# Second-block pre-MLP operand build (post_mix) redistributed between Vector and Pool engines, with a reordered Vector attention step and a shorter TensorE warm-up

A Trainium2 kernel in raw Bass, reviewed for correctness before it was run.

## The reference

~~~python
import jax, jax.numpy as jnp
from jax import lax
import numpy as np
import math
D_MODEL = 2048
BATCH = 1
SEQ = 256
DEPTH = 1
POOL_WIDTH = D_MODEL // 2
POOL_WINDOWS = (2, 4, 8, 16)
POOL_GROUP = POOL_WIDTH // len(POOL_WINDOWS)
LRU_WIDTH = D_MODEL // 2
LRU_HEADS = 8
LRU_HEAD_DIM = LRU_WIDTH // LRU_HEADS
CONV_WIDTH = 4
LRU_C = 8.0
MIX_WIDTH = POOL_WIDTH + LRU_WIDTH
IN_PROJ_WIDTH = POOL_WIDTH + 2 * LRU_WIDTH
PEER_HEADS = 8
PEER_N_KEYS = 128
PEER_N_EXPERTS = PEER_N_KEYS * PEER_N_KEYS
PEER_D_KEY = 256
PEER_HALF = PEER_D_KEY // 2
PEER_TOPK = 16
PEER_CHUNK = 128
EPS = 1e-6
def rmsnorm(x, g):
    xf = x.astype(jnp.float32)
    y = xf * lax.rsqrt(jnp.mean(xf * xf, axis=-1, keepdims=True) + EPS)
    return (y * g.astype(jnp.float32)).astype(x.dtype)
def pool_mixer(u, pool_w, pool_b, pool_scale):
    B, S, _ = u.shape
    uf = u.astype(jnp.float32).reshape(B, S, len(POOL_WINDOWS), POOL_GROUP)
    csum = jnp.cumsum(uf, axis=1)
    pos = jnp.arange(1, S + 1, dtype=jnp.float32)[None, :, None]
    outs = []
    for g, w in enumerate(POOL_WINDOWS):
        c = csum[:, :, g]
        c_prev = jnp.pad(c, ((0, 0), (w, 0), (0, 0)))[:, :S]
        mean = (c - c_prev) / jnp.minimum(pos, float(w))
        outs.append(mean - uf[:, :, g])
    d = jnp.stack(outs, axis=2).astype(u.dtype)
    y = jnp.einsum('bsgi,gij->bsgj', d, pool_w) + pool_b
    return y.reshape(B, S, POOL_WIDTH) * pool_scale
def _lru_combine(left, right):
    a1, b1 = left
    a2, b2 = right
    return a1 * a2, a2 * b1 + b2
def rg_lru_mixer(xb, gate, conv_w, conv_b, gate_a_w, gate_a_b, gate_x_w, gate_x_b, lru_lambda):
    B, S, _ = xb.shape
    xp = jnp.pad(xb, ((0, 0), (CONV_WIDTH - 1, 0), (0, 0)))
    xc = conv_b + xp[:, 0:S] * conv_w[0]
    for k in range(1, CONV_WIDTH):
        xc = xc + xp[:, k:k + S] * conv_w[k]
    xh = xc.reshape(B, S, LRU_HEADS, LRU_HEAD_DIM)
    r = jax.nn.sigmoid(jnp.einsum('bshi,hij->bshj', xh, gate_a_w) + gate_a_b).reshape(B, S, LRU_WIDTH)
    i = jax.nn.sigmoid(jnp.einsum('bshi,hij->bshj', xh, gate_x_w) + gate_x_b).reshape(B, S, LRU_WIDTH)
    log_a = (LRU_C * r.astype(jnp.float32)) * jax.nn.log_sigmoid(lru_lambda.astype(jnp.float32))
    a = jnp.exp(log_a)
    mult = jnp.sqrt(-jnp.expm1(2.0 * log_a))
    b = mult * (i * xc).astype(jnp.float32)
    _, h = lax.associative_scan(_lru_combine, (a, b), axis=1)
    return h.astype(xb.dtype) * jax.nn.gelu(gate)
def peer_ffn(z, peer_wq, keys1, keys2, peer_u, peer_v):
    B, S, D = z.shape
    zt = z.reshape(-1, PEER_CHUNK, D)
    k1 = keys1.astype(jnp.float32)
    k2 = keys2.astype(jnp.float32)
    def chunk(zc):
        q = (zc @ peer_wq).astype(jnp.float32).reshape(PEER_CHUNK, PEER_HEADS, 2, PEER_HALF)
        s1 = jnp.einsum('chd,hkd->chk', q[:, :, 0], k1)
        s2 = jnp.einsum('chd,hkd->chk', q[:, :, 1], k2)
        v1, i1 = lax.top_k(s1, PEER_TOPK)
        v2, i2 = lax.top_k(s2, PEER_TOPK)
        cand = (v1[..., :, None] + v2[..., None, :]).reshape(PEER_CHUNK, PEER_HEADS, PEER_TOPK * PEER_TOPK)
        cand_idx = (i1[..., :, None] * PEER_N_KEYS + i2[..., None, :]).reshape(PEER_CHUNK, PEER_HEADS, PEER_TOPK * PEER_TOPK)
        top_s, top_pos = lax.top_k(cand, PEER_TOPK)
        expert = jnp.take_along_axis(cand_idx, top_pos, axis=-1)
        gate = jax.nn.softmax(top_s, axis=-1)
        u = jnp.take(peer_u, expert, axis=0)
        act = jax.nn.gelu(jnp.einsum('chkd,cd->chk', u, zc))
        v = jnp.take(peer_v, expert, axis=0)
        w = (gate * act.astype(jnp.float32)).astype(zc.dtype)
        return jnp.einsum('chk,chkd->cd', w, v).astype(zc.dtype)
    return lax.map(chunk, zt).reshape(B, S, D)
def first_inputs(seed: int = 0) -> dict:
    key = jax.random.key(seed)
    ks = jax.random.split(key, 24)
    L = DEPTH
    f32 = jnp.float32
    def nrm(k, shape, scale):
        return jax.random.normal(k, shape, f32) * scale
    a0 = jax.random.uniform(ks[12], (L, LRU_WIDTH), f32, 0.9, 0.999) ** (1.0 / LRU_C)
    lru_lambda = jnp.log(a0) - jnp.log1p(-a0)
    return {
        "x": nrm(ks[0], (BATCH, SEQ, D_MODEL), 1.0),
        "norm1_g": 1.0 + nrm(ks[1], (L, D_MODEL), 0.02),
        "w_in": nrm(ks[2], (L, D_MODEL, IN_PROJ_WIDTH), D_MODEL ** -0.5),
        "pool_w": nrm(ks[3], (L, len(POOL_WINDOWS), POOL_GROUP, POOL_GROUP), POOL_GROUP ** -0.5),
        "pool_b": nrm(ks[4], (L, len(POOL_WINDOWS), POOL_GROUP), 0.01),
        "pool_scale": 1.0 + nrm(ks[5], (L, POOL_WIDTH), 0.02),
        "conv_w": nrm(ks[6], (L, CONV_WIDTH, LRU_WIDTH), CONV_WIDTH ** -0.5),
        "conv_b": nrm(ks[7], (L, LRU_WIDTH), 0.01),
        "gate_a_w": nrm(ks[8], (L, LRU_HEADS, LRU_HEAD_DIM, LRU_HEAD_DIM), LRU_HEAD_DIM ** -0.5),
        "gate_a_b": nrm(ks[9], (L, LRU_HEADS, LRU_HEAD_DIM), 0.01),
        "gate_x_w": nrm(ks[10], (L, LRU_HEADS, LRU_HEAD_DIM, LRU_HEAD_DIM), LRU_HEAD_DIM ** -0.5),
        "gate_x_b": nrm(ks[11], (L, LRU_HEADS, LRU_HEAD_DIM), 0.01),
        "lru_lambda": lru_lambda,
        "w_out": nrm(ks[13], (L, MIX_WIDTH, D_MODEL), MIX_WIDTH ** -0.5),
        "norm2_g": 1.0 + nrm(ks[14], (L, D_MODEL), 0.02),
        "peer_wq": nrm(ks[15], (L, D_MODEL, PEER_HEADS * PEER_D_KEY), D_MODEL ** -0.5),
        "peer_keys1": nrm(ks[16], (L, PEER_HEADS, PEER_N_KEYS, PEER_HALF), PEER_HALF ** -0.5),
        "peer_keys2": nrm(ks[17], (L, PEER_HEADS, PEER_N_KEYS, PEER_HALF), PEER_HALF ** -0.5),
        "peer_u": nrm(ks[18], (L, PEER_N_EXPERTS, D_MODEL), D_MODEL ** -0.5),
        "peer_v": nrm(ks[19], (L, PEER_N_EXPERTS, D_MODEL), PEER_HEADS ** -0.5),
        "norm_f_g": 1.0 + nrm(ks[20], (D_MODEL,), 0.02),
    }
def first_block(x, norm1_g, w_in, pool_w, pool_b, pool_scale, conv_w, conv_b, gate_a_w, gate_a_b,
              gate_x_w, gate_x_b, lru_lambda, w_out, norm2_g, peer_wq, peer_keys1, peer_keys2,
              peer_u, peer_v, norm_f_g):
    h = x
    for l in range(DEPTH):
        z = rmsnorm(h, norm1_g[l])
        proj = z @ w_in[l]
        u_pool = proj[..., :POOL_WIDTH]
        x_lru = proj[..., POOL_WIDTH:POOL_WIDTH + LRU_WIDTH]
        g_lru = proj[..., POOL_WIDTH + LRU_WIDTH:]
        y_pool = pool_mixer(u_pool, pool_w[l], pool_b[l], pool_scale[l])
        y_lru = rg_lru_mixer(x_lru, g_lru, conv_w[l], conv_b[l], gate_a_w[l], gate_a_b[l],
                             gate_x_w[l], gate_x_b[l], lru_lambda[l])
        y = jnp.concatenate([y_pool, y_lru], axis=-1)
        h = h + y @ w_out[l]
        h = h + peer_ffn(rmsnorm(h, norm2_g[l]), peer_wq[l], peer_keys1[l], peer_keys2[l],
                         peer_u[l], peer_v[l])
    return rmsnorm(h, norm_f_g)
CHUNK = 64
Q_BLOCK = 128
SB_HEADS = 8
SB_HEAD_DIM = 128
D_SB = SB_HEADS * SB_HEAD_DIM
D_CONV = D_MODEL // 2
CONV_WIDTH_2 = 31
D_FF = 4 * D_MODEL
IN_SPLITS = (D_SB, D_SB, D_SB, D_CONV, D_CONV, D_MODEL, D_MODEL)
D_IN = sum(IN_SPLITS)
def rmsnorm_2(x, g):
    xf = x.astype(jnp.float32)
    y = xf * lax.rsqrt(jnp.mean(xf * xf, axis=-1, keepdims=True) + EPS)
    return (y * g.astype(jnp.float32)).astype(x.dtype)
def layernorm(x, g, b):
    xf = x.astype(jnp.float32)
    mu = jnp.mean(xf, axis=-1, keepdims=True)
    var = jnp.mean(jnp.square(xf - mu), axis=-1, keepdims=True)
    y = (xf - mu) * lax.rsqrt(var + EPS)
    return (y * g.astype(jnp.float32) + b.astype(jnp.float32)).astype(x.dtype)
def stick_breaking_attention(q, k, v):
    b, s, h, dh = q.shape
    scale = 1.0 / math.sqrt(dh)
    outs = []
    for i in range(s // Q_BLOCK):
        t0, t1 = i * Q_BLOCK, (i + 1) * Q_BLOCK
        qb = q[:, t0:t1]
        kb = k[:, :t1]
        vb = v[:, :t1]
        z = jnp.einsum('bqhd,bkhd->bhqk', qb, kb).astype(jnp.float32) * scale
        tq = t0 + jnp.arange(Q_BLOCK)[:, None]
        sk = jnp.arange(t1)[None, :]
        mask = sk < tq
        log_1m = jnp.where(mask, jax.nn.log_sigmoid(-z), 0.0)
        suffix = lax.cumsum(log_1m, axis=3, reverse=True) - log_1m
        a = jnp.where(mask, jnp.exp(jax.nn.log_sigmoid(z) + suffix), 0.0)
        outs.append(jnp.einsum('bhqk,bkhd->bqhd', a.astype(vb.dtype), vb))
    return jnp.concatenate(outs, axis=1)
def causal_depthwise_conv(u, w, bias):
    c = u.shape[-1]
    y = lax.conv_general_dilated(
        u, w.reshape(CONV_WIDTH_2, 1, c).astype(u.dtype),
        window_strides=(1,), padding=[(CONV_WIDTH_2 - 1, 0)],
        dimension_numbers=('NWC', 'WIO', 'NWC'), feature_group_count=c)
    return y + bias
def second_inputs(seed: int = 0) -> dict:
    key = jax.random.key(seed)
    ks = jax.random.split(key, 17)
    L = DEPTH
    nrm = lambda k, shape, fan_in: jax.random.normal(k, shape, jnp.float32) * (fan_in ** -0.5)
    gain = lambda k, shape: 1.0 + 0.02 * jax.random.normal(k, shape, jnp.float32)
    small = lambda k, shape: 0.02 * jax.random.normal(k, shape, jnp.float32)
    return {
        "x": jax.random.normal(ks[0], (BATCH, SEQ, D_MODEL), jnp.float32),
        "g_pre_mix": gain(ks[1], (L, D_MODEL)),
        "w_in": nrm(ks[2], (L, D_MODEL, D_IN), D_MODEL),
        "b_in": small(ks[3], (L, D_IN)),
        "w_dw": nrm(ks[4], (L, CONV_WIDTH_2, D_CONV), CONV_WIDTH_2),
        "b_dw": small(ks[5], (L, D_CONV)),
        "g_conv_ln": gain(ks[6], (L, D_CONV)),
        "b_conv_ln": small(ks[7], (L, D_CONV)),
        "w_sb_out": nrm(ks[8], (L, D_SB, D_MODEL), D_SB),
        "w_conv_out": nrm(ks[9], (L, D_CONV, D_MODEL), D_CONV),
        "w_o": nrm(ks[10], (L, D_MODEL, D_MODEL), D_MODEL),
        "g_post_mix": gain(ks[11], (L, D_MODEL)),
        "g_pre_mlp": gain(ks[12], (L, D_MODEL)),
        "w_up": nrm(ks[13], (L, D_MODEL, D_FF), D_MODEL),
        "w_down": nrm(ks[14], (L, D_FF, D_MODEL), D_FF),
        "g_post_mlp": gain(ks[15], (L, D_MODEL)),
    }
def second_block(x, g_pre_mix, w_in, b_in, w_dw, b_dw, g_conv_ln, b_conv_ln,
              w_sb_out, w_conv_out, w_o, g_post_mix, g_pre_mlp, w_up, w_down,
              g_post_mlp):
    b, s, _ = x.shape
    offs = np.cumsum(IN_SPLITS)[:-1].tolist()
    for l in range(DEPTH):
        h = rmsnorm_2(x, g_pre_mix[l])
        proj = jnp.einsum('bsd,de->bse', h, w_in[l]) + b_in[l]
        q, k, v, glu_a, glu_b, gate_sb, gate_cv = jnp.split(proj, offs, axis=-1)
        hd = (b, s, SB_HEADS, SB_HEAD_DIM)
        o_sb = stick_breaking_attention(q.reshape(hd), k.reshape(hd), v.reshape(hd))
        o_sb = jnp.einsum('bse,ed->bsd', o_sb.reshape(b, s, D_SB), w_sb_out[l])
        u = glu_a * jax.nn.sigmoid(glu_b)
        u = causal_depthwise_conv(u, w_dw[l], b_dw[l])
        u = jax.nn.silu(layernorm(u, g_conv_ln[l], b_conv_ln[l]))
        o_cv = jnp.einsum('bsc,cd->bsd', u, w_conv_out[l])
        merged = jax.nn.sigmoid(gate_sb) * o_sb + jax.nn.sigmoid(gate_cv) * o_cv
        y = jnp.einsum('bsd,de->bse', merged, w_o[l])
        x = x + rmsnorm_2(y, g_post_mix[l])
        h = rmsnorm_2(x, g_pre_mlp[l])
        f = jnp.square(jax.nn.relu(jnp.einsum('bsd,df->bsf', h, w_up[l])))
        f = jnp.einsum('bsf,fd->bsd', f, w_down[l])
        x = x + rmsnorm_2(f, g_post_mlp[l])
    return x
def setup_inputs(seed=0):
    out = dict(first_inputs(seed))
    for name, value in second_inputs(seed + 1).items():
        if name != "x":
            out[name + "_2"] = value
    return out
def reference(
    x, norm1_g, w_in, pool_w, pool_b, pool_scale, conv_w, conv_b, gate_a_w, gate_a_b, gate_x_w,
    gate_x_b, lru_lambda, w_out, norm2_g, peer_wq, peer_keys1, peer_keys2, peer_u, peer_v,
    norm_f_g, g_pre_mix_2, w_in_2, b_in_2, w_dw_2, b_dw_2, g_conv_ln_2, b_conv_ln_2, w_sb_out_2,
    w_conv_out_2, w_o_2, g_post_mix_2, g_pre_mlp_2, w_up_2, w_down_2, g_post_mlp_2,
):
    x = first_block(
        x, norm1_g, w_in, pool_w, pool_b, pool_scale, conv_w, conv_b, gate_a_w, gate_a_b,
        gate_x_w, gate_x_b, lru_lambda, w_out, norm2_g, peer_wq, peer_keys1, peer_keys2, peer_u,
        peer_v, norm_f_g,
    )
    return second_block(
        x, g_pre_mix_2, w_in_2, b_in_2, w_dw_2, b_dw_2, g_conv_ln_2, b_conv_ln_2, w_sb_out_2,
        w_conv_out_2, w_o_2, g_post_mix_2, g_pre_mlp_2, w_up_2, w_down_2, g_post_mlp_2,
    )
_drawn_inputs = setup_inputs
def setup_inputs(seed=0):
    import zlib
    import numpy as np
    out = dict(_drawn_inputs(seed))
    spreads = {}
    factors = {'pool_b': 3.428,
     'gate_a_b': 22.026,
     'gate_x_b': 21.4,
     'g_pre_mix_2': 3.081,
     'g_conv_ln_2': 46.533,
     'b_conv_ln_2': 44.447,
     'g_post_mix_2': 10.321,
     'g_pre_mlp_2': 32.573,
     'g_post_mlp_2': 62.31,
     'b_in_2': 4.02,
     'b_dw_2': 5.443}
    for name, (base, spread) in spreads.items():
        noise = np.random.default_rng([zlib.crc32(name.encode()), seed]).standard_normal(out[name].shape)
        drawn = base * np.exp(spread * noise) if base else spread * noise
        out[name] = __import__('jax').numpy.asarray(drawn.astype(out[name].dtype))
    for name, factor in factors.items():
        out[name] = (out[name] * factor).astype(out[name].dtype)
    return out
~~~

## The kernel before

This version passed the check below.

Parts that the change does not touch are left out, as marked.

~~~python
from contextlib import ExitStack
import concourse.bass as bass
from concourse import mybir
from concourse.alu_op_type import AluOpType as ALU
F32 = mybir.dt.float32
F32R = mybir.dt.float32r
BF16 = mybir.dt.bfloat16
U32 = mybir.dt.uint32
ACT = mybir.ActivationFunctionType
AX = mybir.AxisListType
T = 256
NRAW = 8
NW = 7
HALF = 8 * 128
TAPS = 31
COLS = [("g1", 16), ("pool_b", 8), ("pool_scale", 8), ("conv_w", 32), ("conv_b", 8), ("gab", 8), ("gxb", 8),
        ("lam", 8), ("g2", 16), ("gf", 16), ("gpm", 16), ("b_in", 72), ("w_dw", 8 * TAPS), ("b_dw", 8),
        ("gcl", 8), ("bcl", 8), ("gpost", 16), ("gpmlp", 16), ("gpostmlp", 16), ("eps", 1), ("eps16", 1)]
COL0 = {}
NCOL = 0
for _n, _c in COLS:
    COL0[_n] = NCOL
    NCOL += _c
CI, CTRI, CONE, CIOTA, CRC, CEND = 0, 128, 256, 384, 512, 576
N = 544
LX, PL, GT, OT, WQ = 0, 8, 16, 24, 40
KEPT = 8
UB = [56 + 16 * c for c in range(KEPT)] + [56 + 32 * c for c in range(KEPT, 8)]
VB = [56 + 16 * KEPT + 16 * c for c in range(KEPT)] + [b + 16 for b in UB[KEPT:]]
F0, SG, MG, YO = 312, 352, 384, 400
M0 = 416
UPB = [M0 + 32 * c for c in range(4)]
DNB = [M0 + 16 + 32 * c for c in range(4)]
GROUPS = {LX: 3, F0: 2, M0: 3}
INSIDE = [g + n for g, c in GROUPS.items() for n in range(1, c)]
OUT_ORDER = (6, 7, 4, 5, 2, 3, 0, 1)
POOL_G = (3, 2, 1, 0)
# ... lines 38 to 65 left out
STAGE = [stage_of(u) for u in range(N)]
HALVES = []
for _u in range(N):
    if _u in GROUPS:
        HALVES += [(_u + _n, _p) for _p in range(2) for _n in range(GROUPS[_u])]
    elif _u not in INSIDE:
        HALVES += [(_u, 0), (_u, 1)]
NH = len(HALVES)
POS = [[0, 0] for _ in range(N)]
for _h, (_u, _p) in enumerate(HALVES):
    POS[_u][_p] = _h
BANK = [u + max(0, min(u, YO) - MG) - max(0, min(u, F0) - VB[0]) for u in range(N + 1)]
SCALE_V = list(range(OT)) + list(range(UB[0], VB[0])) + list(range(F0, MG))
SCALED = []
_n = [0, 0]
for _u in range(N):
    _n[_u in SCALE_V] += STAGE[_u][0] in ("lx", "pl", "gt", "wq", "u", "gb", "ga", "qkv", "sg")
    SCALED.append(_n[_u in SCALE_V])
TSQ = []
_n = 0
for _u in range(N):
    TSQ.append(_n)
    _n += {"gt": 1, "ot": 1, "wq": 1, "u": 1, "gb": 1, "ga": 1, "qkv": 1, "sg": 1, "mg": 2, "up": 1}.get(STAGE[_u][0], 0)
    if _u == F0 - 1:
        NORM_TS = _n
        _n += 1
MIX = ((0, 1), (1, 2), (2, 4), (4, 6), (6, 8), (8, 10), (10, 12), (12, 14), (14, 16))
MIX_POOL = (4, 7)
MIX_DVE = [n for n in range(len(MIX)) if n not in MIX_POOL]
MIX_OF = [n for n, (a, b) in enumerate(MIX) for _ in range(a, b)]
def evacuated_at(u):
    held = {0: 4, 1: 4, 2: 4, 3: 5, WQ: WQ + 2, F0: F0 + 3, F0 + 1: F0 + 3, M0: M0 + 3, M0 + 1: M0 + 3, M0 + 2: M0 + 4}
    return [w for w in range(max(0, u - 3), min(u, N)) if held.get(w, w + 1) == u and STAGE[w][0] != "v"]
def split_ahead(u):
    return [h for h in ((6,) if u == 0 else (2 * u + 5, 2 * u + 6)) if h < NH]
NARROW = (M0 - 1, N - 1)
PHASED = [19, OT + 1, MG, YO + 1, M0 + 3, M0 + 5, M0 + 17, M0 + 19] + [
    u for c in range(1, 4) for u in (UPB[c], DNB[c] + 1)]
OUT_E, OUT_D, OUT_P = (0, 1, 2), (3, 4, 5), (6, 7)
OUT_PAIRS = (6, 3, 4, 5, 7)
ROUTE_AT = {61: ((0, 0),), 62: ((1, 0), (2, 0), (3, 0)), 63: ((0, 1), (1, 1)), 64: ((2, 1), (3, 1), (0, 2)),
            65: ((1, 2), (2, 2), (3, 2)), 66: ((0, 3),), 67: ((1, 3), (2, 3), (3, 3))}
INPUT_AT = {9: (0, 1, 2), 11: (3,)}
BETA_AT = {13: (0,), 15: (1,), 17: (2,), 18: (3,)}
SCAN_AT = {16: (0,), 17: (1,), 18: (2, 3), 19: (4, 5), 20: (6, 7)}
GATES_AT = {5: (0, 1), 6: (2,), 7: (3, 4), 8: (5, 6), 9: (7,)}
SPLIT_X = {0: (0,), 3: (1, 2), 7: (3,), 11: (4, 5)}
TAIL_END = [7, 13, 18, 22]
V_LAST = VB[KEPT - 1]
SUMS_AT = {V_LAST + 4 * q + 5 + n: t for q in range(3) for n, t in enumerate(((4 * q, 4 * q + 1), (4 * q + 2,), (4 * q + 3,)))}
def gates_split_at(u):
    if u < VB[0]:
        return (0, range(4)) if u == VB[0] - 1 else None
    if u == VB[0]:
        return 0, range(4, 8)
    c, n = divmod(u - VB[0] + 3, 16)
    return (c, (2 * n, 2 * n + 1)) if n < 4 and 0 < c < KEPT else None
ROUNDS = [(t, h) for h in range(8) for t in range(2)]
TOP_AT, CAND_AT = {}, {}
# ... lines 125 to 132 left out
AT_PE, AT_ACT, AT_DVE = (1, 7, 10), (3, 9, 11), (2, 4, 8)
PAIRED = list(range(F0 + 1, F0 + 5)) + [a + t + 1 for a in AT0 for t in AT_PE] + [SG + 21, SG + 25]
PHASED += [F0 + 5] + [a + t + 2 for a in AT0 for t in (1, 7)] + [AT0[3] + 12, SG + 22, SG + 26]
def attention_at(u, slots):
    return [(a, n) for n, t in enumerate(slots) for a in range(4) if u == AT0[a] + t]
SUM_AT = {SG: (1, 2, 3, 4), SG + 10: (5,), SG + 15: (6,), SG + 19: (7,)}
def silu_at(u):
    n = 2 * (u - SG - 26)
    return (n, n + 1) if 0 <= n < 8 else ()
TAPS_FIVE = range(SG + 4, SG + 9)
DW_READY = {u: sum(w in range(F0 + 1, SG, 5) for v in range(F0, u + 1) for w in evacuated_at(v)) for u in range(F0, MG)}
def build(nc, ins, out):
    ctx = ExitStack()
    with ctx:
        def sb(name, shape, dt=F32):
            return ctx.enter_context(nc.sbuf_tensor(name, shape, dt))
        def ps(name):
            return ctx.enter_context(nc.psum_tensor(name, [128, 512], F32))
        def sem(name):
            return ctx.enter_context(nc.semaphore(name))
        def region(nbytes, name, *layouts):
            out = {}
            for layout in layouts:
                with ExitStack() as c:
                    for n, shape, dt in layout:
                        out[n] = c.enter_context(nc.sbuf_tensor(n, shape, dt))
# ... lines 159 to 163 left out
        ZA = sb("ZA", [128, 16, 512], F32R)
        X = sb("X", [128, 16, T])
# ... lines 166 to 179 left out
        rr = region(32768, "rr_mem",
# ... lines 181 to 191 left out
                    [("rr_pad3", [128, 24, T], F32), ("cd0", [128, 2, 64], F32), ("cd1", [128, 2, 64], F32),
                     ("dg", [128, 4, 256], BF16), ("dgu", [128, 2, 256], U32)],
                    [("U1", [128, 16, T], F32), ("U2", [128, 16, T], F32)],
                    [("SGS", [128, 16, T], F32), ("SGC", [128, 16, T], F32)],
                    [("rr_pad6", [128, 6752], F32),
# ... lines 197 to 209 left out
        GB = [ps(f"G{i}") for i in range(4)]
        MB = [ps(f"M{i}") for i in range(4)]
        scr = nc.dram_tensor("g_scratch", [128 * 128 * T, 1], F32, kind="Internal").ap()
        hscr = nc.dram_tensor("h_scratch", [KEPT - 2, 128, 16 * T], F32, kind="Internal").ap()
        ident, tri, ones, iota = (con[:, c:c + 128] for c in (CI, CTRI, CONE, CIOTA))
        iota16 = con[:, CIOTA:CIOTA + 16]
        ZB, Y, S1, O, CV, A1, Gc = zb["ZB"], ry["Y"], zb["S1"], ry["O"], ry["CV"], rr["A1"], rr["Gc"]
        XC, rg, ig, sqx, U1, U2 = (rr[n] for n in ("XC", "rg", "ig", "sqx", "U1", "U2"))
        XL, UP, upab = [rr["XL0"], rr["XL1"]], [rr["UP0"], rr["UP1"]], [ry["upa"], ry["upb"]]
        Vk, Ik, If, tpf, sm, mr = rr["Vk"], rr["Ik"], rr["If"], rr["tpf"], rr["sm"], [rr["mr0"], rr["mr1"]]
# ... lines 220 to 222 left out
        HB = [Y, A1]
        qkv, VT, neg = zb["qkv"], zb["VT"], zb["neg"]
        zs, sp = [zb["zs0"], zb["zs1"]], [zb["sp0"], zb["sp1"]]
        UC = [rr[f"UC{i}"] for i in range(5)]
        SGS, SGC = rr["SGS"], rr["SGC"]
        def C(name, i=0):
            return col[:, COL0[name] + i:COL0[name] + i + 1]
        def over(r, n):
            return r[:, :].unsqueeze(1).broadcast_to([128, n, T])
        s_raw = [sem(f"s_raw{i}") for i in range(NRAW)]
# ... lines 233 to 242 left out
        s_zxh, s_zx, s_zph, s_zp, s_zgh, s_zg, s_zhh, s_zh, s_zah, s_za = (
            sem(n) for n in ("s_zxh", "s_zx", "s_zph", "s_zp", "s_zgh", "s_zg", "s_zhh", "s_zh", "s_zah", "s_za"))
        s_zih, s_zi, s_zoh, s_zo, s_zch, s_zc, s_zmh, s_zm, s_zrh, s_zr, s_zfh, s_zf = (
            sem(n) for n in ("s_zih", "s_zi", "s_zoh", "s_zo", "s_zch", "s_zc", "s_zmh", "s_zm", "s_zrh", "s_zr", "s_zfh", "s_zf"))
        s_mean, s_root, s_rcp, s_sqr, s_acc = (sem(n) for n in ("s_mean", "s_root", "s_rcp", "s_sqr", "s_acc"))
        s_fo, s_pad, s_gpp, s_sqx, s_fs = (
            sem(n) for n in ("s_fo", "s_pad", "s_gpp", "s_sqx", "s_fs"))
# ... lines 250 to 304 left out
        def low_of(b):
            return b + 1 - sum(BANK[w] < b for w in NARROW)
        def mixed(n):
            a, b = MIX[n]
            if n in MIX_POOL:
# ... lines 310 to 314 left out
        VM = [(MB[0], MB[1]), (GB[0], GB[1]), (GB[2], GB[3]), (MB[2], MB[3])]
# ... lines 316 to 322 left out
        def sync_program(sp_):
# ... lines 324 to 336 left out
            for n in OUT_PAIRS:
                if n in OUT_P:
                    sp_.wait_ge(s_fp, 2 * OUT_P.index(n) + 2)
                else:
                    sp_.wait_ge(s_fd, OUT_D.index(n) + 1)
                sp_.dma_start(out[:, 2 * n:2 * n + 2, :], X[:, 2 * n:2 * n + 2, :]).then_inc(s_out, 16)
            sp_.wait_ge(s_out, 128)
        def tensor_program(pe):
            def operand_ready(u, k):
# ... lines 346 to 348 left out
                elif u == OT and k < 8:
                    pe.wait_ge(s_zp, OUT_ORDER.index(k) + 1)
                elif u == OT:
                    pe.wait_ge(s_zg, k - 7)
# ... lines 353 to 362 left out
                elif u == M0:
                    pe.wait_ge(s_zr, MIX_OF[k] + 1)
                elif u in DNB:
                    pe.wait_ge(s_zf, 16 * c + k + 1)
# ... lines 367 to 373 left out
            def high(u, p, k, G, first):
                w = hi[POS[u][p] % NW][:, k % 8, :]
                Z = weights(u, p)[1]
# ... lines 377 to 393 left out
            def half(u, p):
# ... lines 395 to 397 left out
                if start:
                    bank_free(b)
                ks = list(enumerate(weights(u, p)[2]))
                x = 0
                for step in rhythm(u, p):
# ... lines 403 to 412 left out
            def expert_half(u, p):
# ... lines 414 to 422 left out
                for x in range(2):
                    for h, G in enumerate(VM[q]):
                        zhi, zlo = (ZB[:, 2 * n + x, at:at + 128] for at in (128 * h, 256 + 128 * h))
                        pe.matmul(G[:, :], zhi, whi[:, :, x, :], start=c == 0 and n == 0 and x == 0, stop=False, skip_group_check=True)
# ... lines 427 to 456 left out
            def total(m, a, b=None, sem_a=None, sem_b=None):
                pe.wait_ge(*sem_a)
                t = pe.matmul(MB[m][:, 0:256], ones, a[:, :], start=True, stop=b is None, skip_group_check=True)
                if b is not None:
                    pe.wait_ge(*sem_b)
                    t = pe.matmul(MB[m][:, 0:256], ones, b[:, :], start=False, stop=True, skip_group_check=True)
                return t
            def gates(j):
                M = MB[(j + 1) % 4]
# ... lines 466 to 484 left out
            def scores(i):
                M, S = MB[(14 + i) % 4], tS[TSQ[WQ + i] % 4]
                if i == 0:
                    pe.wait_ge(s_keys, 16)
                if i == 3:
                    pe.wait_ge(s_root, 2)
                if i >= 4:
                    pe.wait_ge(s_route, i - 3)
# ... lines 493 to 497 left out
            def attention(a, step):
# ... lines 499 to 517 left out
                if step == 1:
                    pe.wait_ge(s_spm1, a + 1)
                    pe.wait_ge(s_vt, a + 1)
                    for n in range(2):
                        M, S = MB[(3, 0)[n]], sp[a % 2]
# ... lines 523 to 526 left out
                if step == 2:
                    pe.wait_ge(s_ex, a + 1)
                    pe.wait_ge(s_zt, 2 * a + 1)
                    M, Z = MB[1], zs[a % 2]
# ... lines 531 to 537 left out
            def last_norm():
                pair = [GB[(BANK[N - 1] + n + 1) % 4][:, :] for n in range(len(OUT_E))]
                def add(n, src, first):
                    k = slice(2 * OUT_E[n], 2 * OUT_E[n] + 2)
                    return pe.matmul(pair[n], ident, src[:, k, :].rearrange("p k t -> p (k t)"), start=first, stop=not first,
                                     skip_group_check=True)
                pe.wait_ge(s_join, BANK[N - 1])
                pe.wait_ge(s_rsp, 3)
                add(0, X, True)
                pe.wait_ge(s_sqr, 80)
                pe.wait_ge(s_acc, 75)
                for h in range(2):
                    for squares in (acc[0], tQ[1]):
                        t = pe.matmul(MB[3][:, h:h + 1], squares[:, 128 * h:128 * h + 128], ones[:, 0:1],
                                      start=squares is acc[0], stop=squares is tQ[1], skip_group_check=True)
                t.then_inc(s_mean, 1)
                add(1, X, True)
                pe.wait_ge(s_rcp, 8)
                for M in (MB[2], GB[BANK[N - 1] % 4]):
                    pe.matmul(M[:, 0:256], ones, R2[:, :], start=True, stop=True, skip_group_check=True).then_inc(s_last, 1)
                add(2, X, True)
                for n in range(len(OUT_E)):
                    pe.wait_ge(s_fm, n + 1)
                    add(n, Y, False).then_inc(s_last, 1)
            pe.wait_ge(s_pad, 1)
            for width in (512, 512, 512, 128, 128):
                pe.matmul(MB[3][:, 0:width], zero[:, 0:128], zero[:, 0:width], start=True, stop=True, skip_group_check=True)
            for u in range(N + 1):
                if u == M0:
                    total(0, acc[0], tQ[1], (s_acc, 59), (s_sqr, 64)).then_inc(s_mean, 1)
                    bank_free(BANK[M0])
                    weights_ready(POS[M0][0])
                    for n in range(11):
                        pe.matmul(GB[BANK[M0] % 4][:, :], hi[POS[M0][0] % NW][:, n % 8, :], ZB[:, n % 8, :], start=True, stop=True,
                                  skip_group_check=True)
                if u == N:
                    last_norm()
                    break
                if u in GROUPS:
                    group(u)
                elif STAGE[u][0] == "v":
                    expert_half(u, 0)
                    expert_half(u, 1)
                elif u not in INSIDE:
                    half(u, 0)
                    half(u, 1)
                if u in range(V_LAST + 4, F0, 4):
                    expert_turn((u - V_LAST) // 4 - 1)
                if u == 3:
                    pe.wait_ge(s_con, 32)
                    total(0, tQ[0], tQ[1], (s_fs, 3), (s_fs, 6)).then_inc(s_mean, 1)
                for j in GATES_AT.get(u, ()):
                    gates(j)
                if u in (11, 13, 15, 17):
                    pool_dense((u - 11) // 2)
                if u == WQ + 1:
                    pe.wait_ge(s_pd, 8)
                    total(1, acc[0], None, (s_acc, 15)).then_inc(s_mean, 1)
                if u == WQ + 3:
                    scores(0)
                if WQ + 3 <= u < WQ + 18:
                    scores(u - WQ - 2)
                if u == F0 + 2:
                    total(2, acc[0], None, (s_acc, 45)).then_inc(s_mean, 1)
                    total(3, acc[1], None, (s_acc, 45)).then_inc(s_mean, 1)
                for a, step in attention_at(u, AT_PE):
                    attention(a, step)
                if u == SG + 20:
                    total(2, R1, None, (s_lns, 7)).then_inc(s_mean, 1)
# ... lines 607 to 610 left out
        def walk(u, evac, prep):
# ... lines 612 to 634 left out
            if len(units) > 1:
                for h in halves[:1]:
                    prep(h)
                for n, w in enumerate(units[:-1]):
                    for part in (1, 2, 3):
                        evac(w, part)
# ... lines 641 to 654 left out
        def scalar_program(act):
# ... lines 656 to 667 left out
            def evac(u, part):
                st, i, c = STAGE[u]
                b = tS[TSQ[u] % 4]
                if part == 1:
                    if u == M0 - 1:
                        prep(2 * M0 + 5)
                    if u not in NARROW:
                        low(u)
                if st == "gt" and part == 2:
# ... lines 677 to 731 left out
                if st == "yo" and i < 15 and part == 2:
                    act.activation(U2[:, i, :], Y[:, i, :], ACT.Copy, scale=gpp[:, i:i + 1]).then_inc(s_u, 1)
                    for k in ((0, 1) if i == 0 else (i + 1,)):
                        act.wait_ge(s_xs, k + 1)
                        act.activation(U1[:, k, :], X[:, k, :], ACT.Copy, scale=C("gpmlp", k)).then_inc(s_u, 1)
                    if i < 14:
                        act.activation(Y[:, i, :], Y[:, i, :], ACT.Copy, scale=C("gpost", i)).then_inc(s_yg, 1)
                if u == M0 - 1 and part == 1:
                    G = GB[BANK[u] % 4][:, 0:256]
                    act.wait_ge(s_acc, 59)
                    act.wait_ge(s_mm, done(u))
                    act.activation(tQ[1][:, :], G, ACT.Square).then_inc(s_sqr, 1)
                    act.activation(U2[:, i, :], G, ACT.Copy, scale=gpp[:, i:i + 1]).then_inc(s_u, 1)
                    act.wait_ge(s_mean, 7)
                    act.wait_ge(s_lnx, 1)
                    for r in (MB[3][:, 0:256], R2[:, :]):
                        act.activation(r, MB[0][:, 0:256], ACT.Sqrt, scale=1.0 / 2048, bias=C("eps")).then_inc(s_root, 1)
                    post_mix()
                if u == M0 - 1 and part == 2:
# ... lines 751 to 758 left out
                if st == "dn" and c == 3 and part == 2:
# ... lines 760 to 764 left out
                    if i == 15:
                        act.wait_ge(s_mean, 9)
                        act.activation(rtok, MB[3][:, 0:2], ACT.Sqrt, scale=1.0 / 2048, bias=C("eps")).then_inc(s_root, 1)
                        act.wait_ge(s_last, 2)
                        act.activation(R1[:, :], GB[BANK[u] % 4][:, 0:256], ACT.Copy).then_inc(s_fo, 1)
# ... lines 770 to 776 left out
            def post_mix():
                for n, (a, b) in enumerate(MIX):
                    if n in MIX_POOL:
                        act.wait_ge(s_pmp, 2 * MIX_POOL.index(n) + 2)
                    else:
                        act.wait_ge(s_pmd, 2 * MIX_DVE.index(n) + 2)
                    act.activation(ZA[:, a:b, 0:256], mixed(n), ACT.Copy).then_inc(s_zrh, 1)
                    if n == 6:
                        prep(2 * M0 + 6)
# ... lines 786 to 806 left out
            def gates(j):
                M = MB[(j + 1) % 4]
# ... lines 809 to 831 left out
            def load_h(c):
# ... lines 833 to 835 left out
                act.dma_start(HB[c % 2][:, :, :].rearrange("p j t -> p (j t)"), hscr[c - 2]).then_inc(s_hr[c % 2], 16)
            def attention(a, step):
                h0, Z, S = 2 * a, zs[a % 2], sp[a % 2]
                if step == 0:
# ... lines 840 to 856 left out
            for k in range(16):
                if k in xcut:
                    act.wait_ge(s_x[xcut.index(k)], 16)
                act.activation(ZA[:, k, 0:256], X[:, k, :], ACT.Copy, scale=C("g1", k)).then_inc(s_zxh, 1)
                for h in SPLIT_X.get(k, ()):
# ... lines 862 to 869 left out
            for u in range(N + 1):
# ... lines 871 to 891 left out
                if u == 3:
                    act.wait_ge(s_mean, 1)
                    act.activation(R1[:, :], MB[0][:, 0:256], ACT.Sqrt, scale=1.0 / 2048, bias=C("eps")).then_inc(s_root, 1)
                if u == 3:
                    act.dma_start(ry["poolw"][:, :, :, :], ins["poolw"]).then_inc(s_poolw, 16)
# ... lines 897 to 916 left out
                if u == WQ + 1:
                    act.wait_ge(s_mean, 2)
                    act.activation(R2[:, :], MB[1][:, 0:256], ACT.Sqrt, scale=1.0 / 2048, bias=C("eps")).then_inc(s_root, 1)
                if u == WQ + 2:
                    act.activation(io16[:, :].rearrange("p (a k) -> p a k", a=16), iota16.unsqueeze(2).broadcast_to([128, 16, 16]),
# ... lines 922 to 945 left out
                if u == F0 + 2:
                    act.wait_ge(s_mean, 3)
                    act.activation(R3[:, :], MB[2][:, 0:256], ACT.Sqrt, scale=1.0 / 2048, bias=C("eps")).then_inc(s_root, 1)
                    act.wait_ge(s_nfd, 1)
                    b = tS[NORM_TS % 4]
                    act.activation(b[:, :], b[:, :], ACT.Sqrt, scale=1.0 / 2048, bias=C("eps")).then_inc(s_root, 1)
                for a, step in attention_at(u, AT_ACT):
                    attention(a, step)
                if u in (SG + 12, SG + 13):
                    for j in range(4 * (u - SG - 12), 4 * (u - SG - 12) + 4):
# ... lines 956 to 961 left out
                if u == SG + 24:
                    act.wait_ge(s_mean, 6)
                    act.activation(R1[:, :], MB[3][:, 0:256], ACT.Sqrt, scale=1.0 / 1024, bias=C("eps")).then_inc(s_root, 1)
                for j in silu_at(u - 1):
                    act.wait_ge(s_sil, j + 1)
# ... lines 967 to 982 left out
        def vector_program(dve):
# ... lines 984 to 995 left out
            def ring_free(q):
                if q < 4:
                    return
                if q - 4 == NORM_TS:
                    dve.wait_ge(s_rc, 1)
                    return
                w = max(v for v in range(N) if TSQ[v] <= q - 4 and STAGE[v][0] not in ("lx", "pl", "v", "yo", "dn"))
                st, i, c = STAGE[w]
                if st == "ot":
# ... lines 1005 to 1019 left out
            def evac(u, part):
# ... lines 1021 to 1088 left out
                                             op1=ALU.mult).then_inc(s_rl, 1)
                if st == "up" and part == 3:
                    dve.wait_ge(s_zfh, 16 * c + i + 1)
                    dve.tensor_tensor(ZB[:, i, 256:512], b[:, :], ZB[:, i, 0:256].bitcast(F32),
                                      ALU.subtract).then_inc(s_zf, 1)
                if u == N - 1 and part == 1:
                    dve.wait_ge(s_mm, done(u))
                    dve.tensor_tensor(Y[:, i, :], GB[BANK[u] % 4][:, 0:256], Y[:, i, :], ALU.add).then_inc(s_join, 1)
                if st == "dn" and u < N - 1 and part == 1:
                    if c:
                        dve.wait_ge(s_dy, 16 * (c - 1) + i + 1)
                    elif i == 0:
                        dve.wait_ge(s_rss, 4)
                    join(u, Y[:, i, :])
                if u == N - 1 and part == 2:
                    dve.wait_ge(s_root, 8)
                    dve.reciprocal(rtok, rtok).then_inc(s_rcp, 1)
                    dve.wait_ge(s_rcp, 7)
                    dve.tensor_tensor(R2[:, :].rearrange("p (h t) -> p h t", h=2), ident.unsqueeze(1).broadcast_to([128, 2, 128]),
                                      rtok.unsqueeze(2).broadcast_to([128, 2, 128]), ALU.mult).then_inc(s_rcp, 1)
            def post_mix():
                def lows(n):
                    a, b = MIX[n]
                    dve.wait_ge(s_zrh, n + 1)
                    dve.tensor_tensor(ZA[:, a:b, 256:512], mixed(n), ZA[:, a:b, 0:256].bitcast(F32),
                                      ALU.subtract).then_inc(s_zr, 1)
                dve.wait_ge(s_root, 6)
                for n, (a, b) in enumerate(MIX):
                    if n not in MIX_POOL:
                        m = MIX_DVE.index(n)
                        if m == 2:
                            dve.wait_ge(s_root, 7)
                        if m >= 3:
                            dve.wait_ge(s_zr, MIX_DVE[m - 3] + 1)
                        dve.tensor_tensor(mixed(n), U1[:, a:b, :], over(MB[3][:, 0:256], b - a), ALU.mult).then_inc(s_pmd, 1)
                        dve.wait_ge(s_pmd, 2 * m + 1)
                        dve.tensor_tensor(mixed(n), mixed(n), U2[:, a:b, :], ALU.add).then_inc(s_pmd, 1)
                    if n:
                        lows(n - 1)
                    if n == 6:
                        prep(2 * M0 + 6)
                lows(8)
                dve.wait_ge(s_u, 32)
                dve.tensor_copy(Y[:, 15, :], GB[BANK[M0 - 1] % 4][:, 0:256]).then_inc(s_join, 1)
            def pool_tail(n, u):
                g, b = POOL_G[n], UP[n % 2]
                dve.wait_ge(*scaled(u))
                if n == 0:
                    dve.wait_ge(s_sg, 16)
                    dve.wait_ge(s_con, 32)
                else:
                    dve.wait_ge(s_pmm, n)
                src, w, at = b, 1, TAIL_END[n - 1] if n else 0
                for step in range(g + 1):
                    dst = upab[step % 2]
                    dve.tensor_tensor(dst[:, :, 2 * w:272], src[:, :, 2 * w:272], src[:, :, w:272 - w],
                                      ALU.add).then_inc(s_tail, 1)
                    at += 1
                    dve.wait_ge(s_tail, at)
                    src, w = dst, 2 * w
                dst = upab[(g + 1) % 2]
                rcg = con[:, CRC + 16 * g:CRC + 16 * g + 16].unsqueeze(1).broadcast_to([128, 2, 16])
                dve.tensor_tensor(dst[:, :, 16:32], src[:, :, 16:32], rcg, ALU.mult).then_inc(s_tail, 1)
                dve.scalar_tensor_tensor(out=dst[:, :, 32:272], in0=src[:, :, 32:272], scalar=1.0 / w, in1=b[:, :, 32:272],
                                         op0=ALU.mult, op1=ALU.subtract).then_inc(s_tail, 1)
                dve.wait_ge(s_tail, at + 1)
                dve.tensor_tensor(dst[:, :, 16:32], dst[:, :, 16:32], b[:, :, 16:32], ALU.subtract).then_inc(s_tail, 1)
            def pool_dense(n):
                M = MB[(n + 1) % 4]
# ... lines 1158 to 1167 left out
            def top16(srcs, vals, idxs, width, sem_, at, last):
                R = [mr[t][:, 0:width] for t in range(2)]
# ... lines 1170 to 1183 left out
            def route(i):
                h, s = divmod(i, 2)
                M = MB[(14 + i) % 4]
# ... lines 1187 to 1235 left out
            def gathered(n):
                t, half = divmod(n, 2)
                e = eqs[n % 2]
                for m, w in enumerate((8, 4, 2)):
                    dve.wait_ge(s_pkd, 4 * n + m + 1)
                    dve.tensor_tensor(e[:, :, 0:w, :], e[:, :, 0:w, :], e[:, :, w:2 * w, :], ALU.add).then_inc(s_pkd, 1)
# ... lines 1242 to 1287 left out
            def gate_split(c, pairs):
                B = HB[c % 2]
# ... lines 1290 to 1293 left out
            def depthwise(first, count):
                for x in range(first, min(first + count, 8 * TAPS)):
# ... lines 1296 to 1300 left out
                    else:
                        dve.wait_ge(s_dw, x)
                        dve.scalar_tensor_tensor(out=CV[:, j, :], in0=b[:, k:k + 256], scalar=w, in1=CV[:, j, :],
                                                 op0=ALU.mult, op1=ALU.add).then_inc(s_dw, 1)
            def attention(a, step):
                h0, Z, S = 2 * a, zs[a % 2], sp[a % 2]
                if step == 0:
# ... lines 1308 to 1332 left out
            def squares_sum(p):
                dve.wait_ge(s_sqx, 2 * p + 2)
                for n, w in enumerate((4, 2, 1)):
                    a, b = sqx[:, 8 * p:8 * p + w, :], sqx[:, 8 * p + w:8 * p + 2 * w, :]
                    if n:
# ... lines 1338 to 1340 left out
            for u in range(N + 1):
# ... lines 1342 to 1364 left out
                if u == 3:
                    dve.wait_ge(s_root, 1)
                    dve.reciprocal(R1[:, :], R1[:, :]).then_inc(s_rcp, 1)
                if u == 5:
# ... lines 1369 to 1394 left out
                if u == WQ + 2:
                    token_column()
                if u == WQ + 1:
                    dve.wait_ge(s_root, 2)
                    dve.reciprocal(R2[:, :], R2[:, :]).then_inc(s_rcp, 1)
                if WQ + 6 <= u < WQ + 22 and u % 2 == 0:
                    cand((u - WQ - 6) // 2)
                if u == WQ + 4:
                    route(0)
                if WQ + 4 <= u < WQ + 19:
                    route(u - WQ - 3)
                for step, n in ROUTE_AT.get(u, ()):
                    (match, pick, gathered, place)[step](n)
                if u == 62:
                    softmax(0, 0)
                    softmax(1, 0)
                if u in (63, 66):
                    softmax((u - 63) // 3, 1)
                if u == F0 + 2:
                    b = tS[NORM_TS % 4]
                    dve.wait_ge(s_root, 3)
                    dve.reciprocal(R3[:, :], R3[:, :]).then_inc(s_rcp, 1)
                    dve.wait_ge(s_mean, 4)
                    dve.wait_ge(s_nfp, 1)
                    dve.tensor_tensor(b[:, :], MB[3][:, 0:256], b[:, :], ALU.mult).then_inc(s_nfd, 1)
                    dve.wait_ge(s_root, 4)
                    dve.reciprocal(b[:, :], b[:, :]).then_inc(s_rcp, 1)
                if F0 + 2 <= u < SG + 18:
                    n = min(4 if AT0[0] <= u < SG + 12 and u not in TAPS_FIVE else 5, TAPS * DW_READY[u] - taps)
                    depthwise(taps, n)
                    taps += n
                if u == SG + 18:
                    depthwise(taps, 5)
                    taps += 5
                for a, step in attention_at(u, AT_DVE):
                    attention(a, step)
                if u in (SG + 12, SG + 13):
                    for j in range(4 * (u - SG - 12), 4 * (u - SG - 12) + 4):
                        dve.wait_ge(s_zoh, j + 1)
                        dve.tensor_tensor(ZB[:, j, 256:512], O[:, j, :], ZB[:, j, 0:256].bitcast(F32),
                                          ALU.subtract).then_inc(s_zo, 1)
                if u == SG + 20:
                    dve.wait_ge(s_mean, 5)
                    dve.tensor_scalar(R1[:, :], MB[2][:, 0:256], 1.0 / 1024, None, ALU.mult).then_inc(s_lnu, 1)
                if u == SG + 21:
                    dve.wait_ge(s_lnu, 1)
                    dve.tensor_tensor(CV[:, :, :], CV[:, :, :], over(R1, 8), ALU.subtract).then_inc(s_lnc, 1)
                if u == SG + 23:
                    dve.wait_ge(s_lnq, 1)
                    dve.wait_ge(s_glu, 8)
                    dve.tensor_tensor(O[:, 0:4, :], O[:, 0:4, :], O[:, 4:8, :], ALU.add).then_inc(s_lnt, 1)
                    dve.wait_ge(s_lnt, 1)
                    dve.tensor_tensor(O[:, 0:2, :], O[:, 0:2, :], O[:, 2:4, :], ALU.add).then_inc(s_lnt, 1)
                    dve.wait_ge(s_lnt, 2)
                    dve.tensor_tensor(acc[0][:, :], O[:, 0, :], O[:, 1, :], ALU.add).then_inc(s_lnt, 1)
                if u == SG + 24:
                    dve.wait_ge(s_root, 5)
                    dve.reciprocal(R1[:, :], R1[:, :]).then_inc(s_rcp, 1)
                if u == SG + 25:
                    dve.wait_ge(s_rcp, 5)
                    dve.tensor_tensor(CV[:, :, :], CV[:, :, :], over(R1, 8), ALU.mult).then_inc(s_lnx, 1)
                for j in silu_at(u - 1):
                    dve.wait_ge(s_zch, j + 1)
# ... lines 1458 to 1463 left out
                if M0 + 5 <= u < M0 + 9:
# ... lines 1465 to 1467 left out
                    dve.wait_ge(s_yg, 4 * n + 4)
                    dve.tensor_tensor(Y[:, k, :], Y[:, k, :], over(R1, 4), ALU.mult).then_inc(s_rsd, 1)
                    if n == 3:
                        dve.wait_ge(s_rsd, 4)
# ... lines 1472 to 1492 left out
            dve.wait_ge(s_last, 1)
            root = over(MB[2][:, 0:256], 2)
            for n in OUT_E:
                k = slice(2 * n, 2 * n + 2)
                dve.tensor_tensor(Y[:, k, :], Y[:, k, :], root, ALU.mult).then_inc(s_fm, 1)
            for m, n in enumerate(OUT_D):
                k = slice(2 * n, 2 * n + 2)
                P = MB[(0, 1, 3)[m]][:, :].rearrange("p (k t) -> p k t", k=2)
                dve.tensor_tensor(P, Y[:, k, :], root, ALU.mult).then_inc(s_fm, 1)
            for m, n in enumerate(OUT_D):
                k = slice(2 * n, 2 * n + 2)
                P = MB[(0, 1, 3)[m]][:, :].rearrange("p (k t) -> p k t", k=2)
                dve.wait_ge(s_fm, len(OUT_E) + m + 1)
                dve.tensor_tensor(X[:, k, :], X[:, k, :], P, ALU.add).then_inc(s_fd, 1)
        def pool_program(pool):
# ... lines 1508 to 1510 left out
            def evac(u, part):
# ... lines 1512 to 1514 left out
                if st == "ot" and part == 1:
                    pool.wait_ge(s_join, BANK[u] + 1)
                    pool.tensor_tensor(X[:, i, :], b[:, :], X[:, i, :], ALU.add).then_inc(s_xa, 1)
                    if i:
# ... lines 1519 to 1521 left out
                        pool.tensor_tensor(acc[0][:, :], acc[0][:, :], tQ[(i - 1) % 2][:, :], ALU.add).then_inc(s_acc, 1)
                if st in ("wq", "u") and u not in SCALE_V and part == 1:
                    if u == WQ:
                        pool.wait_ge(s_rcp, 2)
# ... lines 1526 to 1542 left out
                if u == M0 - 1 and part == 1:
                    pool.wait_ge(s_root, 7)
                    for n in MIX_POOL:
                        a, e = MIX[n]
                        pool.tensor_tensor(U1[:, a:e, :], U1[:, a:e, :], over(R2, e - a), ALU.mult).then_inc(s_pmp, 1)
                        pool.wait_ge(s_pmp, 2 * MIX_POOL.index(n) + 1)
                        pool.tensor_tensor(U2[:, a:e, :], U2[:, a:e, :], U1[:, a:e, :], ALU.add).then_inc(s_pmp, 1)
                if st == "dn" and c and u < N - 1 and part == 1:
                    t = tA[BANK[u] % 3]
# ... lines 1552 to 1561 left out
            def gate_kept(c, n):
                k = slice(4 * n, 4 * n + 4)
                B = HB[c % 2]
# ... lines 1565 to 1646 left out
            for m, n in enumerate(OUT_P):
                k = slice(2 * n, 2 * n + 2)
                pool.tensor_tensor(Y[:, k, :], Y[:, k, :], over(R1, 2), ALU.mult).then_inc(s_fp, 1)
                pool.wait_ge(s_fp, 2 * m + 1)
                pool.tensor_tensor(X[:, k, :], X[:, k, :], Y[:, k, :], ALU.add).then_inc(s_fp, 1)
# ... lines 1652 to 1667 left out
def _gemm(w):
    K, N = w.shape
# ... lines 1670 to 1685 left out
def kernel(**inputs):
# ... lines 1687 to 1720 left out
    for name, a in arrays.items():
        a = np.ascontiguousarray(a)
        given[f"in_{name}"] = a
        aps[name] = nc.dram_tensor(f"in_{name}", a.shape, mybir.dt.from_np(a.dtype), kind="ExternalInput").ap()
    out = nc.dram_tensor("out_0", (128, 16, 256), F32, kind="ExternalOutput").ap()
# ... lines 1726 to 1730 left out
~~~

## The change

The change shortens the stretch between the mixer output and the up-projection. Pool takes three two-column mix pieces (2, 4, 6) instead of two. The Vector loop walks only its own pieces and slips the low-half subtraction of an earlier piece between a multiply and its dependent add, so the wait on the multiply is hidden. The dummy TensorE matmuls before `M0` drop from 11 to 9, and Vector attention step 2 now runs ahead of that trip's depthwise taps.

~~~diff
--- before.py
+++ after.py
@@ -89,9 +89,9 @@
     if _u == F0 - 1:
         NORM_TS = _n
         _n += 1
 MIX = ((0, 1), (1, 2), (2, 4), (4, 6), (6, 8), (8, 10), (10, 12), (12, 14), (14, 16))
-MIX_POOL = (4, 7)
+MIX_POOL = (2, 4, 6)
 MIX_DVE = [n for n in range(len(MIX)) if n not in MIX_POOL]
 MIX_OF = [n for n, (a, b) in enumerate(MIX) for _ in range(a, b)]
 def evacuated_at(u):
     held = {0: 4, 1: 4, 2: 4, 3: 5, WQ: WQ + 2, F0: F0 + 3, F0 + 1: F0 + 3, M0: M0 + 3, M0 + 1: M0 + 3, M0 + 2: M0 + 4}
@@ -566,9 +566,9 @@
                 if u == M0:
                     total(0, acc[0], tQ[1], (s_acc, 59), (s_sqr, 64)).then_inc(s_mean, 1)
                     bank_free(BANK[M0])
                     weights_ready(POS[M0][0])
-                    for n in range(11):
+                    for n in range(9):
                         pe.matmul(GB[BANK[M0] % 4][:, :], hi[POS[M0][0] % NW][:, n % 8, :], ZB[:, n % 8, :], start=True, stop=True,
                                   skip_group_check=True)
                 if u == N:
                     last_norm()
@@ -1112,22 +1112,26 @@
                     dve.wait_ge(s_zrh, n + 1)
                     dve.tensor_tensor(ZA[:, a:b, 256:512], mixed(n), ZA[:, a:b, 0:256].bitcast(F32),
                                       ALU.subtract).then_inc(s_zr, 1)
                 dve.wait_ge(s_root, 6)
-                for n, (a, b) in enumerate(MIX):
-                    if n not in MIX_POOL:
-                        m = MIX_DVE.index(n)
-                        if m == 2:
-                            dve.wait_ge(s_root, 7)
-                        if m >= 3:
-                            dve.wait_ge(s_zr, MIX_DVE[m - 3] + 1)
-                        dve.tensor_tensor(mixed(n), U1[:, a:b, :], over(MB[3][:, 0:256], b - a), ALU.mult).then_inc(s_pmd, 1)
-                        dve.wait_ge(s_pmd, 2 * m + 1)
-                        dve.tensor_tensor(mixed(n), mixed(n), U2[:, a:b, :], ALU.add).then_inc(s_pmd, 1)
+                for m, n in enumerate(MIX_DVE):
+                    a, b = MIX[n]
+                    if m == 2:
+                        dve.wait_ge(s_root, 7)
+                    if m >= 3:
+                        dve.wait_ge(s_zr, MIX_DVE[m - 3] + 1)
+                    dve.tensor_tensor(mixed(n), U1[:, a:b, :], over(MB[3][:, 0:256], b - a), ALU.mult).then_inc(s_pmd, 1)
                     if n:
                         lows(n - 1)
-                    if n == 6:
+                    dve.wait_ge(s_pmd, 2 * m + 1)
+                    dve.tensor_tensor(mixed(n), mixed(n), U2[:, a:b, :], ALU.add).then_inc(s_pmd, 1)
+                    if n == 1:
+                        lows(1)
+                    if n + 1 in MIX_POOL and n > 1:
+                        lows(n)
+                    if n == 7:
                         prep(2 * M0 + 6)
+                        lows(7)
                 lows(8)
                 dve.wait_ge(s_u, 32)
                 dve.tensor_copy(Y[:, 15, :], GB[BANK[M0 - 1] % 4][:, 0:256]).then_inc(s_join, 1)
             def pool_tail(n, u):
@@ -1418,17 +1422,21 @@
                     dve.wait_ge(s_nfp, 1)
                     dve.tensor_tensor(b[:, :], MB[3][:, 0:256], b[:, :], ALU.mult).then_inc(s_nfd, 1)
                     dve.wait_ge(s_root, 4)
                     dve.reciprocal(b[:, :], b[:, :]).then_inc(s_rcp, 1)
+                for a, step in attention_at(u, AT_DVE):
+                    if step == 2:
+                        attention(a, step)
                 if F0 + 2 <= u < SG + 18:
                     n = min(4 if AT0[0] <= u < SG + 12 and u not in TAPS_FIVE else 5, TAPS * DW_READY[u] - taps)
                     depthwise(taps, n)
                     taps += n
                 if u == SG + 18:
                     depthwise(taps, 5)
                     taps += 5
                 for a, step in attention_at(u, AT_DVE):
-                    attention(a, step)
+                    if step < 2:
+                        attention(a, step)
                 if u in (SG + 12, SG + 13):
                     for j in range(4 * (u - SG - 12), 4 * (u - SG - 12) + 4):
                         dve.wait_ge(s_zoh, j + 1)
                         dve.tensor_tensor(ZB[:, j, 256:512], O[:, j, :], ZB[:, j, 0:256].bitcast(F32),
~~~

## The check

The check is the build for the chip, then a run in the instruction-level simulator with its race detector on. The run must end, and the outputs must be finite and agree with the reference within bounds. The ways it can end:

A. it passes
B. a data race: two accesses to the same memory (SBUF, PSUM or DRAM) that nothing orders, a PSUM bank conflict among them
C. a semaphore race: a wait that different increments can meet, or an increment or clear that is not ordered with a wait and can change what the wait sees
D. deadlock or hang: instructions wait on each other for ever, whether the build finds the cycle, the simulator stops, or the run times out
E. NaN or inf turns up in an output or on the way
F. wrong values: finite, but they differ from the reference by more than the check allows
G. a read of memory that was never written or still holds another tile's data, or an access out of bounds
H. the build refuses the kernel: no space, an operand or instruction that the hardware rules do not allow, or a check of the builder such as low-precision accumulation
I. the chip stops the program with an error

## The review, before the run

**s_zr and ZA, the low halves in post_mix (least trusted).** `lows(n)` writes `ZA[:, a:b, 256:512]` and increments `s_zr`. TensorE reads ZA in the `M0` group behind `pe.wait_ge(s_zr, MIX_OF[k] + 1)`. That count works only if the n-th increment belongs to piece n, so each piece must be done once and in order.

With `MIX_POOL = (2, 4, 6)`, `MIX_DVE` is [0, 1, 3, 5, 7, 8]. The `lows` calls per trip are:
- n=0: none.
- n=1: `lows(0)` from `if n:`, then `lows(1)`. s_zr = 2.
- n=3: `lows(2)`, then `lows(3)` because 4 is in MIX_POOL. s_zr = 4.
- n=5: `lows(4)`, `lows(5)`. s_zr = 6.
- n=7: `lows(6)`, then `prep`, then the explicit `lows(7)`. s_zr = 8.
- n=8: `if n: lows(n - 1)` is `lows(7)` a second time. s_zr = 9.
- after the loop: `lows(8)`. s_zr = 10.

Piece 7 is done twice, with two consequences.

First, the repeated write to `ZA[:, 12:14, 256:512]` waits only on `s_zrh >= 8`, which is already met. TensorE was released for k=12 and 13 at `s_zr >= 8`, so its reads and this rewrite have no order. The rewritten values are equal, because `mixed(7)` should still be intact, but the accesses still conflict.

Second, k=14 and 15 have `MIX_OF` = 8 and wait for 9, which the repeated `lows(7)` supplies. At that point the add for piece 8, ScalarE's copy into `ZA[:, 14:16, 0:256]` and the `lows(8)` write may all be outstanding. TensorE can read old or half-written operands.

No other visible wait closes this. The `M0` group's weight halves end at 2*M0+5, and ScalarE prepares that one before post_mix. The last reader of bank `BANK[M0 - 1]` does not block the three group banks. Engines order only through semaphores (the Trainium skill, "Trainium Architecture — The Big Picture").

**s_pmd and s_pmp.** DVE gives two increments per piece, in `MIX_DVE` order. ScalarE waits `2 * MIX_DVE.index(n) + 2`, that is 2, 4, 6, 8, 10, 12, and all are reached. Pool gives 6, and ScalarE waits 2, 4, 6. A hidden fixed wait for the old DVE total of 14 would hang, but none is visible.

**Wait cycles in post_mix.** `lows(3)`, `lows(5)` and the first `lows(7)` each follow the add that ScalarE needs. `lows(2)`, `lows(4)` and `lows(6)` need only Pool and ScalarE. No cycle found.

**PSUM reuse of mixed(n).** The guard `MIX_DVE[m - 3] + 1` asks for 1, 2 and 4 at m = 3, 4, 5. The counts held then are 4, 6 and at least 8, each after the right piece. `s_root >= 7` still precedes m=2, so both square roots have finished reading `MB[0]`. Moving `lows` between multiply and add touches another piece's buffer.

**Pool's pieces.** Pool waits `s_root >= 7`. ScalarE issues those roots after its U1 and U2 writes, so columns 2:4 and 10:12 are ready. The column ranges are disjoint from DVE's. Its `R2` factor holds the same root as `MB[3]`.

**Warm-up.** Nine matmuls still index `n % 8` inside `hi` and `ZB`. Their result is later overwritten by a start. Safe.

**Attention.** Step 2 moves ahead of the taps in the same trip, while steps 0 and 1 stay after them. TensorE step 1 is at offset 7 and DVE step 2 at offset 8, so its producer stands in an earlier trip. `s_dw` counts are unchanged, and zs and sp alternate by parity. The bodies are not shown; this looks safe.

**Shapes and numerics.** No shape, dtype or formula changes. Wrong values could come only from the early read of columns 14 and 15, and the race detector should report the unordered accesses first.

Chances: A 3%, B 89%, C 2%, D 2%, E 0.5%, F 2%, G 0.5%, H 0.5%, I 0.5%.

Forecast: B

## The result

The version failed with a data race.

~~~text
RaceCondition: Single-core race (core 0)
WRITE(ZA) without proper synchronization with prior op WRITE(ZA) which is DVE instruction #2258, but this WRITE is only synchronized with DVE instructions through #2256.
Prior Instruction I-13219 : DVE TensorTensor wait:S[s_zrh]>=8 out=[dt.float32r@ZA_set+6400:[[8192, 128], [512, 2], [1, 256]]] in=[dt.float32@M2_set:[[512, 128], [1, 512]], dt.float32@ZA_set+6144:[[8192, 128], [512, 2], [1, 256]]] op=AluOpType.subtract  update:S[s_zr]++1
Current Instruction I-13223 : DVE TensorTensor wait:S[s_zrh]>=8 out=[dt.float32r@ZA_set+6400:[[8192, 128], [512, 2], [1, 256]]] in=[dt.float32@M2_set:[[512, 128], [1, 512]], dt.float32@ZA_set+6144:[[8192, 128], [512, 2], [1, 256]]] op=AluOpType.subtract  update:S[s_zr]++1
~~~

## The repair

A later version passed the same check. Against the failing version:

~~~diff
--- before.py
+++ after.py
@@ -1107,36 +1107,51 @@
                     dve.tensor_tensor(R2[:, :].rearrange("p (h t) -> p h t", h=2), ident.unsqueeze(1).broadcast_to([128, 2, 128]),
                                       rtok.unsqueeze(2).broadcast_to([128, 2, 128]), ALU.mult).then_inc(s_rcp, 1)
             def post_mix():
                 def lows(n):
                     a, b = MIX[n]
                     dve.wait_ge(s_zrh, n + 1)
                     dve.tensor_tensor(ZA[:, a:b, 256:512], mixed(n), ZA[:, a:b, 0:256].bitcast(F32),
                                       ALU.subtract).then_inc(s_zr, 1)
                 dve.wait_ge(s_root, 6)
-                for m, n in enumerate(MIX_DVE):
+                def times(n):
                     a, b = MIX[n]
+                    m = MIX_DVE.index(n)
                     if m == 2:
                         dve.wait_ge(s_root, 7)
                     if m >= 3:
                         dve.wait_ge(s_zr, MIX_DVE[m - 3] + 1)
                     dve.tensor_tensor(mixed(n), U1[:, a:b, :], over(MB[3][:, 0:256], b - a), ALU.mult).then_inc(s_pmd, 1)
-                    if n:
-                        lows(n - 1)
-                    dve.wait_ge(s_pmd, 2 * m + 1)
+                def plus(n):
+                    a, b = MIX[n]
+                    dve.wait_ge(s_pmd, 2 * MIX_DVE.index(n) + 1)
                     dve.tensor_tensor(mixed(n), mixed(n), U2[:, a:b, :], ALU.add).then_inc(s_pmd, 1)
-                    if n == 1:
-                        lows(1)
-                    if n + 1 in MIX_POOL and n > 1:
-                        lows(n)
-                    if n == 7:
-                        prep(2 * M0 + 6)
-                        lows(7)
+                times(0)
+                plus(0)
+                times(1)
+                lows(0)
+                plus(1)
+                lows(1)
+                times(3)
+                lows(2)
+                plus(3)
+                times(5)
+                lows(3)
+                lows(4)
+                plus(5)
+                times(7)
+                lows(5)
+                prep(2 * M0 + 6)
+                lows(6)
+                plus(7)
+                times(8)
+                lows(7)
+                plus(8)
                 lows(8)
                 dve.wait_ge(s_u, 32)
                 dve.tensor_copy(Y[:, 15, :], GB[BANK[M0 - 1] % 4][:, 0:256]).then_inc(s_join, 1)
             def pool_tail(n, u):
                 g, b = POOL_G[n], UP[n % 2]
                 dve.wait_ge(*scaled(u))
                 if n == 0:
                     dve.wait_ge(s_sg, 16)
                     dve.wait_ge(s_con, 32)
~~~

## Which parts matter

Each of these was run through the same check:

- only the part of the repair at lines 1116 to 1118 (from `for m, n in enumerate(MIX_DVE):`) of the failing version: deadlocked ("DeadlockException: Deadlock detected! / simulate(): machine quiescent with 71 timeline(s) still parked — deadlock: /   core 0 I-13185: parked on SemWait { wait: SyncWait { sync_type: semaphore, id: 157, ant_name: Some("s_zrh"), wait_mode: sem_ge_imm, wait_value: Some(9), wait_reg: None }, receive_overhead_ns: 7 }")

## Why

The fault is that piece 7 has its low halves written twice in the new `post_mix` loop. One call is `lows(7)` under `if n == 7:`. The other is `lows(n - 1)` under `if n:`, in the trip for n=8.

`MIX_DVE` is now [0, 1, 3, 5, 7, 8]. The loop therefore calls `lows` for 0, 1, 2, 3, 4, 5, 6, 7, 7, and the call after the loop adds 8. That is ten calls for nine pieces. The old loop walked every piece and called `lows(n - 1)` once for each n above 0. The new loop has special cases for the pieces it skips, but 7 and 8 are adjacent in `MIX_DVE`, and `if n:` does not exclude that pair.

The message fits this count. Both instructions carry `wait:S[s_zrh]>=8`, and `lows(n)` waits for `n + 1`, so both are `lows(7)`. Both write `ZA_set+6400`, which is 12*512 + 256: the low half of column 12, with column 13 one step of 512 further on. `MIX[7]` is (12, 14).

The second write waits for eight `s_zrh` increments. ScalarE makes the eighth after `s_pmd` reaches 2*4 + 2 = 10, which is DVE's add for piece 7. That add comes before the first `lows(7)`, so the wait proves nothing about that write. The wait at m=5 asks for `s_zr` of only 4, which is earlier still. "Only synchronized … through #2256" against prior op #2258 fits add(7) as #2256 and first `lows(7)` as #2258, if `prep(2 * M0 + 6)` issues one DVE instruction. Its body is left out.

The same extra call also shifts the count. The repeat raises `s_zr` to 9 before the add for piece 8. TensorE waits `MIX_OF[k] + 1` = 9 for k = 14 and 15, so it may read those operands too early. The message shown does not report that.

The repair splits the body into `times` and `plus` and writes out the order by hand. What removes the fault is that `lows(0)` to `lows(8)` now each appear exactly once and in order. This is a cure: no wait was added for the checker, the second write is gone, and the ninth `s_zr` increment again means piece 8. The other moves, such as `lows(3)` and `lows(5)` coming later and `lows(6)` after `prep`, are scheduling and are not needed to remove the duplicate. That judgement comes from the code, since they were not run apart.

The partial run does not test the race. With only lines 1116 to 1118 replaced, the loop header becomes `def times(n):` and the whole body becomes a function that nothing calls. DVE then goes from its `s_root` wait straight to `lows(8)`, which waits for `s_zrh` of 9. ScalarE's `post_mix` begins with piece 0 and waits for `s_pmd` of 2, which only the uncalled body would give. ScalarE stays there, so DVE stays parked, as reported.

`MIX_POOL = (2, 4, 6)`, the nine warm-up matmuls and the attention reordering all remain in the passing version, so none of them is a fault by itself. A smaller repair would be `if n and n != 8:` in the failing loop, or dropping the explicit `lows(7)` (not run). The evidence does not settle whether other problems lay behind the first report in the failing version.

## On a chip

The reported pair rewrites what should be the same values from one engine, so it would probably do little harm by itself. The extra `s_zr` increment is a real hazard: it lets TensorE read ZA columns 14 and 15 before ScalarE and DVE have written them, and wrong sums would follow whenever TensorE gets there first. This rests on the code and on the Trainium skill's "Trainium Architecture — The Big Picture", by which engines are ordered only through semaphores; no chip run is shown.

## The review in hindsight

The forecast was right, and for the right cause. The deciding step was listing the `lows` calls trip by trip with the running `s_zr` value, down to "`if n: lows(n - 1)` is `lows(7)` a second time. s_zr = 9."

One step was incomplete. The review noted that the repeated write waits only on a value "which is already met", but then named only TensorE's reads as the unordered party. The tool reported the repeat against DVE's own first write. The review did not ask whether two DVE writes to the same bytes had a wait between them. The code answers that: the wait for eight `s_zrh` increments leads back through ScalarE's wait for `s_pmd` of 10 to add(7), which precedes the first `lows(7)`, and the wait at m=5 asks for `s_zr` of only 4.

## What to carry to other kernels

When a loop over all pieces becomes a loop over a subset with special cases for the skipped ones, write out every call in order and check that each piece appears exactly once, above all where two kept pieces are neighbours. A duplicate can harm twice: it rewrites a buffer, and, if it also signals, it moves a counting semaphore one step ahead, so that a consumer waiting for the last piece is released by the wrong increment. Two DVE writes to the same bytes also need a wait that reaches the first write, or an explicit drain between them: this checker did not accept program order alone for the pair here.
